# A change to a kernel

A Trainium2 kernel in Tile. Each change is traced through the code before it is run; then its result is given, and at the end why.

## The inputs

From the reference program:

~~~python
D_MODEL = 2048
BATCH = 1
SEQ = 512
DEPTH = 1
GDN_HEADS = 8
GDN_DK = 128
GDN_DV = 128
GDN_CONV = 4
GDN_CHUNK = 64
GDN_QK = GDN_HEADS * GDN_DK
GDN_V = GDN_HEADS * GDN_DV
GDN_CONV_CH = 2 * GDN_QK + GDN_V
SWA_HEADS = 16
SWA_KV_HEADS = 4
SWA_HEAD_DIM = 64
SWA_WINDOW = 128
SWA_BLOCK = 128
SWA_Q = SWA_HEADS * SWA_HEAD_DIM
SWA_KV = SWA_KV_HEADS * SWA_HEAD_DIM
REL_BUCKETS = 32
REL_MAX_DIST = 128
EPS = 1e-6
IN_SPLITS = (GDN_QK, GDN_QK, GDN_V, GDN_V, GDN_HEADS, GDN_HEADS,
             SWA_Q, SWA_KV, SWA_KV, SWA_Q, D_MODEL, D_MODEL)
IN_COLS = sum(IN_SPLITS)
kernel_name = "hybrid_gdn_swa_gated_merge_block"
_first_inputs = setup_inputs
_narrow_inputs = setup_inputs
~~~

The reference program's inputs, by name, type and shape:

~~~text
x: float32 [1, 512, 2048]
c: float32 [1, 2048]
w_ada: float32 [1, 2048, 6144]
b_ada: float32 [1, 6144]
norm_gain: float32 [1, 2048]
w_in: float32 [1, 2048, 10768]
conv_w: float32 [1, 4, 3072]
a_log: float32 [1, 8]
dt_bias: float32 [1, 8]
gdn_norm_gain: float32 [1, 128]
q_norm_gain: float32 [1, 64]
k_norm_gain: float32 [1, 64]
sinks: float32 [1, 16]
rel_bias: float32 [32, 16]
w_branch_gdn: float32 [1, 1024, 2048]
w_branch_swa: float32 [1, 1024, 2048]
w_out: float32 [1, 2048, 2048]
~~~

## The kernel

This version passes the check below. Parts that the changes do not touch are left out, as marked.

~~~python
from contextlib import ExitStack
import concourse.bass as bass
import concourse.tile as tile
from concourse import mybir
from concourse._compat import with_exitstack
F32 = mybir.dt.float32
F32R = mybir.dt.float32r
I32 = mybir.dt.int32
AF = mybir.ActivationFunctionType
ALU = mybir.AluOpType
AX = mybir.AxisListType
PSUM = bass.MemoryType.PSUM
DRAM = bass.MemoryType.DRAM
P = 128
T = 512
NT = T // P
D = 2048
KT = D // P
GH = 8
SH = 16
KVH = 4
HD = 64
EPS = 1e-6
QA, KA, VA, ZA, BA = 0, 1024, 2048, 3072, 4096
# ... lines 25 to 33 stand in the diff
    tc: tile.TileContext,
    x, c, w_ada, b_ada, norm_gain, w_in, conv_w, a_log, dt_bias, gdn_norm_gain,
    q_norm_gain, k_norm_gain, sinks, rel_bias, w_branch_gdn, w_branch_swa, w_out,
    cst, out,
):
    nc = tc.nc
    V, S, G, TE, SY = nc.vector, nc.scalar, nc.gpsimd, nc.tensor, nc.sync
    x, out = x[0], out[0]
    w_ada, w_in, w_out = w_ada[0], w_in[0], w_out[0]
    w_bg, w_bs = w_branch_gdn[0], w_branch_swa[0]
    kp = ctx.enter_context(tc.tile_pool(name="kp", bufs=1))
    hp = ctx.enter_context(tc.tile_pool(name="hp", bufs=1))
    wp = ctx.enter_context(tc.tile_pool(name="wp", bufs=3))
    sp = ctx.enter_context(tc.tile_pool(name="sp", bufs=1))
    tp = ctx.enter_context(tc.tile_pool(name="tp", bufs=2))
    pa = ctx.enter_context(tc.tile_pool(name="pa", bufs=4, space=PSUM))
    pq = ctx.enter_context(tc.tile_pool(name="pq", bufs=4, space=PSUM))
    dp = ctx.enter_context(tc.tile_pool(name="dp", bufs=1, space=DRAM))
    ctx.enter_context(tc.manual_schedule())
    uid = [0]
    def nm(s):
        uid[0] += 1
        return f"{s}_{uid[0]}"
    def s4(name, dt=F32):
        return sp.tile([P, 1024], dt, tag="s4", name=nm(name), bufs=NS4)
    def s2(name, dt=F32):
        return sp.tile([P, 512], dt, tag="s2", name=nm(name), bufs=NS2)
    def hslot(q, w, name, dt=F32):
        return hp.tile([P, 4, 512], dt, tag=f"h{q}{('hi', 'lo')[w]}", name=nm(name))
    def small(name, n, bufs=2):
        return tp.tile([P, n], F32, tag=f"{name}", name=nm(name), bufs=bufs)
    def side(name):
        return pq.tile([P, 512], F32, tag="side", name=nm(name))
    def acc(name):
        return pa.tile([P, 512], F32, tag="acc", name=nm(name))
    def v3(t, a):
        return t.rearrange("p (a n) -> p a n", a=a)
    def flat(t):
        return t.rearrange("p a n -> p (a n)")
    def bc(t, n):
# ... lines 74 to 91 stand in the diff
            if hf == 0:
                if t % 2 == 0:
                    x2 = v3(flat(hslot(2, t // 2, "x2")), 2)
                xx = x2[:, t % 2]
            else:
# ... lines 97 to 102 stand in the diff
    krow = s2("krow")[:, 0:HD]
    wab = s4("wab")
    def late_loads():
        SY.dma_start(rows[:, 0:8], a_log.broadcast_to([P, 8]))
        SY.dma_start(rows[:, 8:16], dt_bias.broadcast_to([P, 8]))
        SY.dma_start(rows[:, 16:32], sinks.broadcast_to([P, 16]))
        SY.dma_start(relb, rel_bias)
        SY.dma_start(gkrow, q_norm_gain.broadcast_to([P, HD]))
        SY.dma_start(krow, k_norm_gain.broadcast_to([P, HD]))
        SY.dma_start(v3(wab[:, 0:KT * 16], KT), w_in[:, BA:BA + 16].rearrange("(a p) n -> p a n", p=P))
    cols = kp.tile([P, 2, P], F32, name="cols")
# ... lines 114 to 122 stand in the diff
        V.tensor_scalar(tmp, xin, -1.0, 87.0, op0=ALU.mult, op1=ALU.min)
        S.activation(tmp, tmp, AF.Exp)
        V.tensor_scalar(tmp, tmp, 1.0, None, op0=ALU.add)
        V.reciprocal(o, tmp)
    cc = kp.tile([P, 2, 16], F32, name="cc")
    sigmoid(cc[:, 0], cols[:, 0, 0:16], cc[:, 1])
    V.tensor_tensor(cc[:, 0], cc[:, 0], cols[:, 0, 0:16], op=ALU.mult)
    ccol = cc[:, 0]
    def rsqrt(o, xin, n, scale, eps):
        v = small("rs_v", n)
        t = small("rs_t", n)
        V.tensor_scalar(v, xin, float(scale), float(eps), op0=ALU.mult, op1=ALU.add)
        V.tensor_scalar(t.bitcast(I32), v.bitcast(I32), 1, None, op0=ALU.logical_shift_right)
        V.tensor_scalar(o.bitcast(I32), t.bitcast(I32), -1, 0x5F3759DF, op0=ALU.mult, op1=ALU.add)
        for _ in range(3):
            V.tensor_tensor(t, o, o, op=ALU.mult)
            V.scalar_tensor_tensor(t, t, -0.5, v, op0=ALU.mult, op1=ALU.mult)
            V.scalar_tensor_tensor(o, t, 1.5, o, op0=ALU.add, op1=ALU.mult)
    def split(hi, lo, src, E=V):
        S.copy(hi, src)
        E.tensor_tensor(lo, src, hi.bitcast(F32), op=ALU.subtract)
    def mm3(o, whi, wlo, mhi, mlo, start, stop):
        TE.matmul(o, lhsT=whi, rhs=mhi, start=start, stop=False)
        TE.matmul(o, lhsT=whi, rhs=mlo, start=False, stop=False)
        TE.matmul(o, lhsT=wlo, rhs=mhi, start=False, stop=stop)
    units, halves = [], []
    raws, casts = {}, {}
    lanes = []
# ... lines 151 to 158 stand in the diff
            raws[u] = wp.tile([P, 1024], F32, tag="wraw", name=nm("wraw"), bufs=3)
# ... lines 160 to 171 stand in the diff
            s = run.s
            run.s += 1
            while ndma[0] < len(units) and ndma[0] <= halves[min(s + 2, len(halves) - 1)][0] + 1:
                w_dma(ndma[0])
                ndma[0] += 1
            w_cast(s + 2)
            for l_ in list(lanes):
                if next(l_, l_) is l_:
                    lanes.remove(l_)
            u, hf, mm, after = halves[s]
            mm(*casts.pop(s))
            if after:
                after()
    run.s = 0
    cons, rel, hot = [], [], []
    def consumer():
        while True:
            while rel:
# ... lines 190 to 195 left out
    hhi, hlo = [None] * 4, [None] * 4
    AB = kp.tile([P, 2, KT], F32, name="AB")
    ada_v = w_ada.rearrange("(a p) (s n) -> p a s n", p=P, s=3)
    NP = 64
    wada = {}
    def ada_dma(p):
        if p >= NP:
            return
        j, u = divmod(p, 8)
        if p < 40 and u < 4:
            if u % 2 == 0:
                ada_dma.w2 = v3(flat(hslot(3, u // 2, "wada")), 2)
            w = ada_dma.w2[:, u % 2]
        else:
            w = s4("wada")
        w = w.rearrange("p (k s n) -> p k s n", k=2, s=2)
# ... lines 212 to 274 stand in the diff
        st = {}
        def tap(s):
            wcol = (3 - s) * 24 + ct
            V.scalar_tensor_tensor(st["o"][:, s:], src[:, :T - s], cw[:, wcol:wcol + 1], st["o"][:, s:],
                                   op0=ALU.mult, op1=ALU.add)
        def a():
            st["o"] = o()
            S.activation(st["o"], src, AF.Copy, scale=cw[:, 3 * 24 + ct:3 * 24 + ct + 1])
            tap(1)
            tap(2)
        def b():
            tap(3)
            th = th_tile()
            S.activation(th, st["o"], AF.Tanh, scale=0.5)
            V.scalar_tensor_tensor(st["o"], th, 1.0, st["o"], op0=ALU.add, op1=ALU.mult)
        return [a, b]
    def silu2(o, src):
        th = th_tile()
        S.activation(th, src, AF.Tanh, scale=0.5)
        V.scalar_tensor_tensor(o, th, 1.0, src, op0=ALU.add, op1=ALU.mult)
    zd = dp.tile([4, P, 1024], F32, name="zd")
    oad = dp.tile([8, P, 1024], F32, name="oad")
    tgd = dp.tile([16, P, 1024], F32, name="tgd")
    class Group:
        def __init__(self, g):
            self.g = g
            self.kq, self.vT, self.zs = [None] * 4, [None] * 2, [None] * 2
            order = (KA, QA, ZA, VA)
            self.kinds = (0, 1, 3, 2)
            self.cols = [o + 512 * g + 256 * i for o in order for i in range(2)]
        def dst(self, kind, h):
            if kind == 2:
                if self.vT[h // 2] is None:
                    self.vT[h // 2] = v3(s4("vT"), 2)
                return self.vT[h // 2][:, h % 2]
            if self.kq[h] is None:
                self.kq[h] = v3(s4("kq"), 2)
            return self.kq[h][:, kind]
        def use(self, ci, m, src):
            h, kind = 2 * (ci % 2) + m, self.kinds[ci // 2]
            queue = hot if self.g else cons
            if kind == 3:
                def z():
                    if h % 2 == 0:
                        self.zs[h // 2] = v3(s4("zs"), 2)
                    silu2(self.zs[h // 2][:, h % 2], src)
                def put():
                    SY.dma_start(zd[2 * self.g + h // 2], flat(self.zs[h // 2]))
                queue.extend([z, put] if h % 2 else [z])
            else:
                queue.extend(conv_steps(lambda: self.dst(kind, h), src, self.cols[ci] // P + m))
    def plan_T(w, col, consume, nk=4, tiles=None):
        st = {}
        tiles = tiles or h_tile
        def mm(kq, hf):
            def f(hi, lo):
                if not st:
                    st["ac"] = [acc("acc") for _ in range(2)]
                for m in range(2):
                    ms = slice(m * P, (m + 1) * P)
                    for i in range(2):
                        k = kq * 4 + hf * 2 + i
                        mm3(st["ac"][m], hi[:, i, ms], lo[:, i, ms], *tiles(k), k == 0, k == 4 * nk - 1)
            return f
        def after():
            for m in range(2):
                consume(m, st["ac"][m])
# ... lines 342 to 348 stand in the diff
            def f(hi, lo):
                if not st:
                    while hot:
                        hot.pop(0)()
                    st["ac"] = [acc("acct") for _ in range(NT)]
                for t in range(NT):
                    tsl = slice(t * P, (t + 1) * P)
                    sh, sl = (z[:, tsl] for z in tile_of(k))
                    TE.matmul(st["ac"][t], lhsT=sh, rhs=hi[:, 0], start=(k == 0), stop=False)
                    TE.matmul(st["ac"][t], lhsT=sh, rhs=lo[:, 0], start=False, stop=False)
                    TE.matmul(st["ac"][t], lhsT=sl, rhs=hi[:, 0], start=False, stop=(k == KT - 1))
                    if k == KT - 1:
                        consume(t, st["ac"][t])
            return f
# ... lines 363 to 408 stand in the diff
    alr = kp.tile([P, P], F32R, name="alr")
    def hc(t):
        return t.rearrange("p (h c) -> p h c", h=GH)
    def gdn_gates():
        nw = KT * 16 + 112
        V.memset(wab[:, KT * 16:nw], 0.0)
        wabr = s4("wabr", F32R)
        wabh, wabl = wabr[:, 0:nw], wabr[:, 512:512 + nw]
        split(wabh, wabl, wab[:, 0:nw])
        S.copy(alr, alow)
        S.activation(rows[:, 0:8], rows[:, 0:8], AF.Exp)
        yield
        psab = side("ps_ab")
        for k in range(KT):
            q, r = divmod(k, 4)
            ws = slice(16 * k, 16 * k + P)
            mm3(psab, wabh[:, ws], wabl[:, ws], hhi[q][:, r], hlo[q][:, r], k == 0, k == KT - 1)
            if k % 4 == 3:
                yield
        abT = s2("abT")
        S.copy(abT[0:32], psab[0:32])
        yield
        psab = side("ps_abT")
        for t in range(NT):
            TE.transpose(psab[:, t * 32:t * 32 + 32], abT[0:32, t * P:(t + 1) * P], ident[0:32, 0:32])
        ab = kp.tile([P, NT, 16], F32, name="ab")
        S.copy(ab, v3(psab[:, 0:128], 4)[:, :, 0:16])
        abv = ab.rearrange("p c (w h) -> p w h c", w=2)
        yield
        V.tensor_copy(hc(t0), abv[:, 0])
        V.tensor_scalar(t1, t0, -1.0, 87.0, op0=ALU.mult, op1=ALU.min)
        S.activation(t1, t1, AF.Exp)
        V.tensor_tensor(hc(t0), abv[:, 1], rows[:, 8:16].unsqueeze(2).broadcast_to([P, GH, NT]), op=ALU.add)
        S.activation(t2, t0, AF.Abs)
        S.activation(t2, t2, AF.Exp, scale=-1.0)
        V.tensor_scalar(t1, t1, 1.0, None, op0=ALU.add)
        V.reciprocal(beta, t1)
        V.tensor_scalar(hbeta, beta, 0.5, None, op0=ALU.mult)
        V.tensor_scalar(t1, t0, 0.0, None, op0=ALU.max)
        V.tensor_scalar(t3, t2, 2.0, None, op0=ALU.add)
        V.reciprocal(t3, t3)
        V.tensor_tensor(t2, t2, t3, op=ALU.mult)
        V.tensor_tensor(t3, t2, t2, op=ALU.mult)
        yield
        V.tensor_scalar(t0, t3, 2.0 / 19, 2.0 / 17, op0=ALU.mult, op1=ALU.add)
        for n in (15, 13, 11, 9, 7, 5, 3, 1):
            V.tensor_tensor(t0, t0, t3, op=ALU.mult)
            V.tensor_scalar(t0, t0, 2.0 / n, None, op0=ALU.add)
        V.tensor_tensor(t0, t0, t2, op=ALU.mult)
        V.tensor_tensor(t0, t0, t1, op=ALU.add)
        V.scalar_tensor_tensor(hc(gg), hc(t0), -1.0, rows[:, 0:8].unsqueeze(2).broadcast_to([P, GH, NT]),
                               op0=ALU.mult, op1=ALU.mult)
        gh = s2("gh", F32R)
        S.copy(gh[:, 0:32], gg)
        V.tensor_tensor(t0, gg, gh[:, 0:32].bitcast(F32), op=ALU.subtract)
# ... lines 464 to 466 left out
        psg = side("ps_g")
        for i, m in enumerate((uincl, alow, ones)):
            TE.matmul(psg[:, i * 32:(i + 1) * 32], lhsT=m, rhs=gg, start=True, stop=True)
        S.activation(flat(gv[:, 3:6]), psg[:, 0:96], AF.Exp)
        yield
    def gdn_group(gr):
        g, kq, vT = gr.g, gr.kq, gr.vT
        hs = slice(16 * g, 16 * g + 16)
# ... lines 475 to 478 left out
        def decay(c_):
            ugt = s4("ug", F32R)
            ug = ugt.rearrange("p (w h n) -> p w h n", w=2, h=4)
            for w, t in ((0, t1), (1, t0)):
                G.tensor_tensor(ug[:, w], uincl.unsqueeze(1).broadcast_to([P, 4, P]),
                                bc(g3(gs(t))[:, :, c_], P), op=ALU.mult)
            return ugt
        def decay2(ugt):
            psd = side("ps_dec")
            for w in range(2):
                TE.matmul(psd, lhsT=alr, rhs=ugt[:, w * 512:(w + 1) * 512], start=(w == 0), stop=(w == 1))
            dec = s2("dec")
            S.activation(dec, psd, AF.Exp)
            d3 = v3(dec, 4)
            G.affine_select(d3, d3, pattern=[[0, 4], [1, P]], compare_op=ALU.is_ge, fill=0.0,
# ... lines 494 to 496 left out
        ss = small("ss", 32)
        junkp = tp.tile([P, P], F32, tag="junkp", name=nm("junkp"), bufs=1)
        for h in range(4):
            for w in range(2):
                pt = side("ps_tok")
                for c_ in range(NT):
                    TE.transpose(pt[:, c_ * P:(c_ + 1) * P], kq[h][:, w, c_ * P:(c_ + 1) * P], ident)
                for c_ in range(NT):
                    S.activation(junkp, pt[:, c_ * P:(c_ + 1) * P], AF.Square,
                                 accum_out=ss[:, w * 16 + h * 4 + c_:w * 16 + h * 4 + c_ + 1])
# ... lines 507 to 509 left out
                elif i >= 3:
# ... lines 511 to 514 left out
        rsqrt(flat(rr[:, 0:2]), ss, 32, 1.0, 4 * EPS)
        rk, rq, bk, nbe, kd = (rr[:, i] for i in range(5))
        V.tensor_scalar(rq, rq, P ** -0.5, None, op0=ALU.mult)
        V.tensor_tensor(bk, gs(beta), rk, op=ALU.mult)
        V.scalar_tensor_tensor(nbe, bk, -1.0, gs(eG), op0=ALU.mult, op1=ALU.mult)
        V.tensor_tensor(kd, gs(ekd), rk, op=ALU.mult)
        yield
        la = []
        Ln = [v3(s4("Ln"), 8) for _ in range(2)]
        for c_ in range(NT + 1):
            if c_ < NT:
                cs_ = slice(c_ * P, (c_ + 1) * P)
                l4 = s4("la").rearrange("p (h w n) -> p h w n", h=4, w=2)
                la.append(l4)
                for hp_ in range(2):
                    pk = side("ps_kk")
                    for i in range(2):
                        h = 2 * hp_ + i
                        TE.matmul(pk[:, i * 256:(i + 1) * 256], lhsT=kq[h][:, 0, cs_], rhs=kq[h][:, :, cs_],
# ... lines 534 to 540 left out
            if c_ > 0:
                p_ = c_ - 1
                pt = side("ps_L")
                for h in range(4):
                    TE.transpose(pt[:, h * P:(h + 1) * P], la[p_][:, h, 0], ident)
                for h in range(4):
                    S.activation(Ln[p_ // 2][:, (p_ % 2) * 4 + h], pt[:, h * P:(h + 1) * P], AF.Copy,
                                 scale=bk[:, h * 4 + p_:h * 4 + p_ + 1])
                G.memset(la[p_][:, :, 0], 0.0)
# ... lines 550 to 555 left out
        G.memset(Xb[0:B6], 0.0)
        G.memset(Xb[0:B6, 0:1024:33], 1.0)
        for b in range(4):
            for a in range(2):
                SY.dma_start(
                    scr[0, b * 16 + a * 8:b * 16 + a * 8 + 8].rearrange("c (i j) -> i c j", i=32),
                    Ln[a][32 * b:32 * b + 32, :, 32 * b:32 * b + 32])
        G.dma_start(Lb[0:B6], scr[0])
        for _ in range(WAIT):
            yield
        cost = 0.0
        for j in range(31):
# ... lines 568 to 572 left out
            V.tensor_tensor(Xb3[0:B6, j + 1:, 0:m], Xb3[0:B6, j + 1:, 0:m], t3_, op=ALU.subtract)
            cost += 2 * (70 + n * m / 0.96)
            if cost > SOLVE:
                cost = 0.0
                yield
        G.dma_start(scr[1], Xb[0:64])
        XN = s4("XN")
        xn = v3(XN[:, 0:512], 16)
        for b in range(4):
            G.dma_start(XN[32 * b:32 * b + 32, 0:512].rearrange("p (c n) -> p c n", c=16),
# ... lines 583 to 587 left out
        for _ in range(WAIT + 1):
# ... lines 589 to 659 left out
        st = None
# ... lines 661 to 709 left out
        for h in range(4):
            for c_ in range(NT):
                S.activation(junkp, kv[h][:, 1, c_ * P:(c_ + 1) * P], AF.Square,
                             accum_out=os_[:, h * 4 + c_:h * 4 + c_ + 1])
            if h % 2:
                yield
        V.tensor_tensor(os_, os_, rq, op=ALU.mult)
        V.tensor_tensor(os_, os_, rq, op=ALU.mult)
        f = small("of", 16)
        rsqrt(f, os_, 16, 1.0 / P, EPS)
        V.tensor_tensor(f, f, rq, op=ALU.mult)
# ... lines 721 to 766 left out
    def swa_keys():
# ... lines 768 to 796 left out
        yield from turn_keys(kTl)
    obT = []
    class Attn:
        def __init__(self, g):
            self.g = g
        def norm(self):
            g = self.g
            rsqrt(flat(rs_[:, 4 * g:4 * g + 4]), flat(sq[:, 4 * g:4 * g + 4]), 16, 1.0 / HD, EPS)
            self.qhl = [s4("qhl", F32R).rearrange("p (t h w d) -> p t h w d", t=2, h=4, w=2) for _ in range(2)]
        def prep(self, ts):
            g = self.g
            for t in ts:
# ... lines 809 to 812 left out
                S.copy(qv[:, :, 0], q3)
                V.tensor_tensor(qv[:, :, 1], q3, qv[:, :, 0].bitcast(F32), op=ALU.subtract)
        def load(self):
            self.bias = v3(s4("bias"), 4)
            SY.dma_start(self.bias, bass.AP(vecd.tensor, vecd.offset + (4 * self.g) * P * 384 + 127,
                                            [[383, P], [P * 384, 4], [1, 256]]))
        def turn_q(self, i):
            if i == 0:
                self.qT = []
            self.qT.append(v3(s4("qT", F32R), 2))
            for h in (2 * i, 2 * i + 1):
                pt = side("ps_qT")
                for t in range(NT):
                    TE.transpose(pt[:, t * P:(t + 1) * P],
                                 self.qhl[t // 2][:, t % 2, h].rearrange("p w d -> p (w d)").bitcast(F32), ident)
                S.copy(self.qT[i][:, h % 2], pt)
        def logits(self, n):
            g = self.g
            pl = [side("ps_l") for _ in range(2)]
            k0 = max(n - 1, 0) * P
            n0 = 128 if n == 0 else 0
            for h in range(4):
                o = pl[h // 2][:, (h % 2) * 256:(h % 2) * 256 + 256]
                qs = self.qT[h // 2][:, h % 2, n * P:(n + 1) * P]
                TE.matmul(o, lhsT=qs, rhs=kTh[g // 2][:, g % 2, k0:k0 + 256], start=True, stop=False)
                TE.matmul(o, lhsT=qs, rhs=kTl[g // 2][:, g % 2, k0:k0 + 256], start=False, stop=True)
            pe = v3(s4("pe"), 4)
            mx = tp.tile([P, 5, 4], F32, tag="mx", name=nm("mx"), bufs=4)
            for h in range(4):
                o = pl[h // 2][:, (h % 2) * 256:(h % 2) * 256 + 256 - n0]
                V.tensor_tensor_reduce(pe[:, h, n0:], o, self.bias[:, h, n0:],
                                       1.0, -3e38, op0=ALU.add, op1=ALU.max, accum_out=mx[:, 0, h:h + 1])
# ... lines 845 to 847 left out
            V.tensor_tensor(mx[:, 4], sk, mx[:, 2], op=ALU.add)
            return pe, mx
        def soft(self, n, pe, mx):
            n0 = 128 if n == 0 else 0
            for h in range(4):
                S.activation(pe[:, h, n0:], pe[:, h, n0:], AF.Exp, bias=mx[:, 2, h:h + 1],
                             accum_out=mx[:, 3, h:h + 1])
            S.activation(mx[:, 4], mx[:, 4], AF.Exp)
        def turn(self, n, pe):
            pT = {}
            for kb in range(1 if n == 0 else 0, 2):
                pt = side("ps_pT")
                for h in range(4):
                    TE.transpose(pt[:, h * P:(h + 1) * P], pe[:, h, kb * P:(kb + 1) * P], ident)
                pT[kb] = s2("pT")
                if kb:
                    S.copy(pT[kb], pt)
# ... lines 865 to 867 left out
        def values(self, n, pT, mx):
            g = self.g
            V.tensor_tensor(mx[:, 3], mx[:, 3], mx[:, 4], op=ALU.add)
            V.reciprocal(mx[:, 3], mx[:, 3])
            V.tensor_scalar(mx[:, 3], mx[:, 3], 0.5, None, op0=ALU.mult)
            if n == 0:
                self.osb = s4("osb").rearrange("p (t n) -> p t n", t=NT)
            pv = side("ps_pv")
            for h in range(4):
                for kb in pT:
                    t = n - 1 + kb
                    TE.matmul(pv[:, h * HD:(h + 1) * HD], lhsT=pT[kb][:, h * P:(h + 1) * P],
# ... lines 880 to 883 left out
        def finish(self):
            ob = obT[self.g]
            for i in range(2):
                pt = side("ps_obT")
                for n in range(NT):
                    TE.transpose(pt[:, n * P:(n + 1) * P], self.osb[:, n, i * P:(i + 1) * P], ident)
                V.tensor_tensor(ob[:, i], pt, ob[:, i], op=ALU.mult)
        def store(self):
            SY.dma_start(oad[4 + self.g], flat(obT[self.g]))
    def swa_attend():
        heads = [Attn(g) for g in range(4)]
        prep = []
        for g in range(4):
            a_ = heads[g]
            prep.append([a_.norm, lambda a_=a_: a_.prep((0, 1)), lambda a_=a_: a_.prep((2, 3)),
                         a_.load, lambda a_=a_: a_.turn_q(0), lambda a_=a_: a_.turn_q(1)])
# ... lines 900 to 902 left out
        st = {}
        NI = 16
        todo = []
        for i in range(NI + 3):
            if 0 <= i - 3 < NI:
                g, n = divmod(i - 3, 4)
# ... lines 909 to 911 left out
            if i < NI:
                g, n = divmod(i, 4)
# ... lines 914 to 917 left out
            if 0 <= i - 2 < NI:
                g, n = divmod(i - 2, 4)
                st[i - 2, "pT"] = heads[g].turn(n, st[i - 2, "pe"][0])
            if 0 <= i - 1 < NI:
                g, n = divmod(i - 1, 4)
                heads[g].soft(n, *st[i - 1, "pe"])
            for _ in range(2):
# ... lines 925 to 927 left out
        while todo:
            todo.pop(0)()
            yield
    def plan_z(g):
        zsb = []
        def consume(m, a):
            def step():
                if m == 0:
                    zsb.append(v3(s4("zsb"), 2))
                silu2(zsb[0][:, m], a)
                if m == 1:
                    obT.append(zsb[0])
            hot.append(step)
        plan_T(w_in, ZB + 256 * g, consume)
    def plan_gl(ph, m2):
        st = {}
        def consume(m, a):
            def step():
                if m == 0:
                    st["t"] = v3(s4("tg"), 2)
                S.activation(st["t"][:, m], a, AF.Tanh, scale=0.5)
            def put():
                SY.dma_start(tgd[ph * 8 + m2], flat(st["t"]))
            hot.extend([step, put] if m else [step])
        plan_T(w_in, (GLB if ph else GLA) + 256 * m2, consume)
    opair = {}
    def load_branches():
        for i in range(8):
            o_ = s4("oT")
            SY.dma_start(o_, oad[i])
            yield
            yield
            h_, l_ = s4("oh", F32R), s4("ol", F32R)
            for hf in range(2):
                hs = slice(hf * 512, (hf + 1) * 512)
                split(h_[:, hs], l_[:, hs], o_[:, hs])
                yield
            opair[i] = (v3(h_, 2), v3(l_, 2))
    mh, ml = [None] * 4, [None] * 4
    def plan_y(m2):
        tg, ac = {}, {}
        def tiles(ph):
            def f(k):
                h_, l_ = opair[4 * ph + k // 2]
# ... lines 972 to 980 stand in the diff
                def step():
                    V.scalar_tensor_tensor(tg[ph][:, m], tg[ph][:, m], 1.0, a, op0=ALU.add, op1=ALU.mult)
                def merge():
                    V.tensor_tensor(tg[0][:, m], tg[0][:, m], tg[1][:, m], op=ALU.add)
                    q, r = divmod(2 * m2 + m, 4)
                    if r == 0:
                        mh[q] = hslot(q, 0, "mh", F32R)
                        ml[q] = hslot(q, 1, "ml", F32R)
                    split(mh[q][:, r], ml[q][:, r], tg[0][:, m])
                hot.extend([step, merge] if ph else [step])
            return f
# ... lines 992 to 1002 stand in the diff
            ga = s2("ga")
            bg = s2("bg")[0:1]
            SY.dma_start(bg, b_ada[:, 2 * D + ch * 512:2 * D + (ch + 1) * 512])
            us = {}
            def load(ku):
                us[ku] = v3(s4("wgate"), 2)
                SY.dma_start(us[ku], w_ada[ku * 256:(ku + 1) * 256, 2 * D + ch * 512:2 * D + (ch + 1) * 512]
                             .rearrange("(a p) n -> p a n", p=P))
            load(0)
            yield
            load(1)
            yield
            for ku in range(8):
                if ku + 2 < 8:
                    load(ku + 2)
                for i in range(2):
                    k = 2 * ku + i
                    if k == 0:
                        V.tensor_scalar(ga, us[ku][:, i], ccol[:, k:k + 1], None, op0=ALU.mult)
                    else:
                        V.scalar_tensor_tensor(ga, us[ku][:, i], ccol[:, k:k + 1], ga, op0=ALU.mult, op1=ALU.add)
                del us[ku]
                yield
            V.tensor_tensor(ga[0:1], ga[0:1], bg, op=ALU.add)
# ... lines 1027 to 1033 stand in the diff
        return mh[k // 4][:, k % 4], ml[k // 4][:, k % 4]
    def plan_out(ch):
        csl = slice(ch * 512, (ch + 1) * 512)
        xo = []
        def load():
            for i in range(2):
# ... lines 1040 to 1046 stand in the diff
                V.tensor_tensor(y, y, xo[t // 2][:, t % 2], op=ALU.add)
                SY.dma_start(out[t * P:(t + 1) * P, csl], y)
            if ch == 3:
                step()
                step2()
            else:
                rel.append(step)
# ... lines 1054 to 1064 stand in the diff
        plan_T(w_in, col, lambda m, a, ci=ci: g1.use(ci, m, a))
    n_g1 = len(halves)
    for m2 in range(8):
        plan_gl(0, m2)
    n_gla = len(halves)
    for ch in (2, 0, 1):
        plan_swa(ch)
    n_swa = len(halves)
    for g in range(4):
        plan_z(g)
    for m2 in range(8):
        plan_gl(1, m2)
    n_glb = len(halves)
    for m2 in range(8):
        plan_y(m2)
# ... lines 1080 to 1119 stand in the diff
    run(n_start - 8)
    V.scalar_tensor_tensor(gkrow, gkrow, HD ** -0.5, krow, op0=ALU.mult, op1=ALU.mult)
    def gdn_all():
        yield from gdn_gates()
        while cons:
            yield
        yield from gdn_group(g0)
        while run.s < n_g1 + 5:
            yield
        yield from gdn_group(g1)
        yield from swa_bias()
        while run.s < n_swa + 2 or cons:
            yield
        yield from swa_attend()
        yield from load_branches()
    def keys_lane():
        while run.s < n_gla + 18 or cons:
            yield
        yield from swa_keys()
    def gate_lane():
        while run.s < n_glb + 2:
            yield
        yield from gate_all()
    lanes.append(gdn_all())
    lanes.append(keys_lane())
    lanes.append(gate_lane())
    run(n_glb - run.s)
    while len(lanes) > 2:
        for l_ in list(lanes[1:2]):
            if next(l_, l_) is l_:
                lanes.remove(l_)
    run(len(halves) - run.s)
    while rel or hot or cons:
        (rel or hot or cons).pop(0)()
_INS = ["x", "c", "w_ada", "b_ada", "norm_gain", "w_in", "conv_w", "a_log", "dt_bias", "gdn_norm_gain",
        "q_norm_gain", "k_norm_gain", "sinks", "rel_bias", "w_branch_gdn", "w_branch_swa", "w_out"]
def _constants():
# ... lines 1157 to 1159 left out
    cst = np.zeros((128, 640), np.float32)
    cst[:, 0:128] = r[:, None] == r[None, :]
    cst[:, 128:256] = r[:, None] <= r[None, :]
    cst[:, 256:384] = r[:, None] > r[None, :]
    cst[:, 384:512] = 1.0
    for t in range(128):
# ... lines 1166 to 1170 left out
        cst[b, 512 + t] = 1.0
    return cst
def kernel(**inputs):
    import numpy as np
    import concourse.bacc as bacc
    from concourse.bass_utils import run_bass_kernel_spmd
    nc = bacc.Bacc("TRN2", target_bir_lowering=False, num_devices=1)
    arrays, args = {}, []
    for name in _INS:
        a = np.ascontiguousarray(inputs[name])
        arrays[f"in_{name}_dram"] = a
        args.append(nc.dram_tensor(f"in_{name}_dram", a.shape, mybir.dt.from_np(a.dtype), kind="ExternalInput").ap())
    cst = _constants()
    arrays["in_cst_dram"] = cst
    args.append(nc.dram_tensor("in_cst_dram", cst.shape, F32, kind="ExternalInput").ap())
    args.append(nc.dram_tensor("out_0_dram", (1, T, D), F32, kind="ExternalOutput").ap())
# ... lines 1187 to 1190 left out
~~~

## The check

Each version is built for the chip and then run in the instruction-level simulator with its race detector on. The run must end, and the outputs must be finite and agree with the reference within bounds. A version can fail by a data race, a semaphore race, a deadlock, NaN or inf, wrong values, a read of memory that it has not written, or a refusal by the build. The simulator fills memory that was never written with NaN and refuses most reads of bytes that still belong to an earlier tile. Tile gives a tile its slot at its first write; tiles of one tag take their slots in the order in which the code first writes them, while other ready work may be reordered; a deadlock over slots is found when the kernel is built.

## Change 1, to the kernel above

~~~diff
--- before.py
+++ after.py
@@ -25,9 +25,10 @@
 QB, KB, ZB, GLA, GLB = 4112, 5136, 5648, 6672, 8720
 NEG = -1e30
 NS4, NS2 = 22, 6
-LEAD, PRE = 8, 4
-WAIT, SOLVE, POOL = 3, 1300.0, 64
-ADA = [(0, 1, 2, 3), (0, 1, 2, 3), (7,)]
+EARLY = 1
+WAIT, SOLVE, POOL = 3, 1300.0, 500
+STAGES = ((0, 2), (2, 2), (4, 4), (8, 4), (12, 4))
+ADA = ["VATVATVT", "VAVTVAVT", "VAVAVAVV"]
 @with_exitstack
 def tile_hybrid_block(
     ctx: ExitStack,
@@ -74,18 +75,21 @@
         return t.unsqueeze(len(t.shape)).broadcast_to([*t.shape, n])
     vecs = v3(s4("vecs")[:, 0:256], 2)
     V.memset(vecs, 0.0)
+    cs = kp.tile([P, 640], F32, name="cs")
     S.dma_start(vecs[0:16, 0], c[0].rearrange("(a n) -> a n", n=P))
-    cs = kp.tile([P, 640], F32, name="cs")
-    S.dma_start(cs, cst)
+    S.dma_start(cs[:, 0:128], cst[:, 0:128])
+    S.dma_start(vecs[16:32, 0], norm_gain[0].rearrange("(a n) -> a n", n=P))
+    S.dma_start(vecs[32:80, 0], b_ada[0].rearrange("(a n) -> a n", n=P))
+    S.dma_start(vecs[80:81, 0], gdn_norm_gain)
+    S.dma_start(vecs[0:96, 1], conv_w[0].rearrange("t (a n) -> (t a) n", n=P))
+    S.dma_start(cs[:, 128:640], cst[:, 128:640])
     ident = cs[:, 0:128]
     uincl = cs[:, 128:256]
     alow = cs[:, 256:384]
     ones = cs[:, 384:512]
     onehot = cs[0:32, 512:640]
-    S.dma_start(vecs[16:32, 0], norm_gain[0].rearrange("(a n) -> a n", n=P))
-    S.dma_start(vecs[32:80, 0], b_ada[0].rearrange("(a n) -> a n", n=P))
-    S.dma_start(vecs[80:81, 0], gdn_norm_gain)
-    S.dma_start(vecs[0:96, 1], conv_w[0].rearrange("t (a n) -> (t a) n", n=P))
+    one = kp.tile([P, 1], F32, name="one")
+    V.memset(one, 1.0)
     xt = [[None, None] for _ in range(NT)]
     for hf in range(2):
         for t in range(NT):
@@ -97,6 +101,12 @@
                 xx = s4("x")
             SY.dma_start(xx, x[t * P:(t + 1) * P, hf * 1024:(hf + 1) * 1024])
             xt[t][hf] = xx
+    xss = kp.tile([P, 2, NT], F32, name="xss")
+    junk = v3(flat(hslot(1, 0, "junk")), 2)
+    def square(hf, t):
+        S.activation(junk[:, 0], xt[t][hf], AF.Square, accum_out=xss[:, hf, t:t + 1])
+    for t in range(NT):
+        square(0, t)
     rows = kp.tile([P, 32], F32, name="rows")
     relb = kp.tile([32, 16], F32, name="relb")
     gkrow = kp.tile([P, HD], F32, name="gkrow")
@@ -114,9 +124,8 @@
     ps = side("ps_cols")
     for i in range(2):
         TE.transpose(ps[:, i * P:(i + 1) * P], vecs[:, i], ident)
-    S.copy(flat(cols), ps[:, 0:256])
+    V.tensor_copy(flat(cols), ps[:, 0:256])
     gains = cols[:, 0, 16:32]
-    b_sh, b_sc = cols[:, 0, 32:48], cols[:, 0, 48:64]
     cw = cols[:, 1]
     ghalf = kp.tile([P, 1], F32, name="ghalf")
     def sigmoid(o, xin, tmp):
@@ -151,8 +160,19 @@
     def unit(src, a):
         units.append((src, a))
         return len(units) - 1
-    def half(u, hf, mm, after=None):
-        halves.append((u, hf, mm, after))
+    def half(u, view, mm, after=None):
+        halves.append((u, view, mm, after))
+    def before(s, f):
+        u, view, mm, after = halves[s]
+        def g(hi, lo):
+            f()
+            mm(hi, lo)
+        halves[s] = (u, view, g, after)
+    def by_rows(a, hf):
+        return lambda raw: v3(raw, a)[:, hf * (a // 2):(hf + 1) * (a // 2)]
+    def by_cols(a, hf):
+        n = 512 // a
+        return lambda raw: v3(raw, a)[:, :, hf * n:(hf + 1) * n]
     def w_dma(u):
         if u < len(units):
             src, a = units[u]
@@ -160,12 +180,13 @@
             SY.dma_start(v3(raws[u], a), src.rearrange("(a p) n -> p a n", p=P))
     def w_cast(s):
         if s < len(halves):
-            u, hf = halves[s][:2]
+            u, view = halves[s][:2]
             hi = wp.tile([P, 512], F32R, tag="whi", name=nm("whi"), bufs=4)
             lo = wp.tile([P, 512], F32R, tag="wlo", name=nm("wlo"), bufs=4)
-            split(hi, lo, raws[u][:, hf * 512:(hf + 1) * 512], G if s < POOL else V)
-            a = units[u][1] // 2
-            casts[s] = (v3(hi, a), v3(lo, a))
+            src = view(raws[u])
+            hi, lo = v3(hi, src.shape[1]), v3(lo, src.shape[1])
+            split(hi, lo, src, G if s < POOL else V)
+            casts[s] = (hi, lo)
     ndma = [0]
     def run(n):
         for _ in range(n):
@@ -212,63 +233,81 @@
         for s_ in range(2):
             SY.dma_start(w[:, :, s_], ada_v[:, 2 * u:2 * u + 2, s_, 256 * j:256 * j + 256])
         wada[p] = w
-    def ada_steps(lead):
+    def ada_steps():
         for j in range(8):
-            on_pe = ADA[min(j, 2)]
+            who = ADA[min(j, 2)]
             ps = side("ps_mod")
-            accd = None
-            npe = len(on_pe)
+            pe = [u for u in range(8) if who[u] == "T"]
+            acc_, px = {}, []
+            def add(E, t, col):
+                if E == "V":
+                    if E in acc_:
+                        V.scalar_tensor_tensor(acc_[E], t, col, acc_[E], op0=ALU.mult, op1=ALU.add)
+                    else:
+                        acc_[E] = v3(s2("accv"), 2)
+                        V.tensor_scalar(acc_[E], t, col, None, op0=ALU.mult)
+                else:
+                    if E not in acc_:
+                        acc_[E] = v3(s2("acca"), 2)
+                        S.activation(acc_[E], t, AF.Copy, scale=col)
+                    else:
+                        S.activation(t, t, AF.Copy, scale=col)
+                        G.tensor_tensor(acc_[E], acc_[E], t, op=ALU.add)
             for u in range(8):
-                ada_dma(8 * j + u + lead)
                 w = wada.pop(8 * j + u)
-                if u in on_pe:
+                if u in pe:
                     for s_ in range(2):
                         for b in range(2):
-                            col = (s_ * 2 + b) * 8 + on_pe.index(u)
+                            col = (s_ * 2 + b) * 8 + pe.index(u)
                             for i in range(2):
                                 k = 2 * u + i
                                 TE.matmul(ps[:, col:col + 1], lhsT=w[:, i, s_, b * P:(b + 1) * P],
                                           rhs=ccol[:, k:k + 1], start=(i == 0), stop=(i == 1))
                 else:
                     for i in range(2):
-                        k = 2 * u + i
-                        if accd is None:
-                            accd = v3(s2("accd"), 2)
-                            V.tensor_scalar(accd, w[:, i], ccol[:, k:k + 1], None, op0=ALU.mult)
-                        else:
-                            V.scalar_tensor_tensor(accd, w[:, i], ccol[:, k:k + 1], accd,
-                                                   op0=ALU.mult, op1=ALU.add)
-                if u < 7:
-                    yield
-            px = []
-            for i in range(2):
-                k = 2 * j + i
-                px.append(side("ps_xT"))
-                hfk, kk = divmod(k * P, 1024)
-                for t in range(NT):
-                    TE.transpose(px[i][:, t * P:(t + 1) * P], xt[t][hfk][:, kk:kk + P], ident)
-            yield
+                        add(who[u], w[:, i], ccol[:, 2 * u + i:2 * u + i + 1])
+                if u > 3:
+                    ada_dma(8 * j + u + 8)
+                elif u % 2:
+                    ada_dma(8 * j + u + 7)
+                    ada_dma(8 * j + u + 8)
+                if u == 5:
+                    for i in range(2):
+                        k = 2 * j + i
+                        px.append(side("ps_xT"))
+                        hfk, kk = divmod(k * P, 1024)
+                        for t in range(NT):
+                            TE.transpose(px[i][:, t * P:(t + 1) * P], xt[t][hfk][:, kk:kk + P], ident)
+                if u == 6 and "A" in acc_:
+                    V.tensor_tensor(acc_["V"], acc_["V"], acc_["A"], op=ALU.add)
+                if j == 1 and u % 2 == 1:
+                    S.activation(xt[u // 2][1], xt[u // 2][1], AF.Copy, scale=xr[:, u // 2:u // 2 + 1])
+                yield
+            npe = len(pe)
             for s_ in range(2):
                 for b in range(2):
                     col = (s_ * 2 + b) * 8 + npe
-                    TE.matmul(ps[:, col:col + 1], lhsT=accd[:, s_, b * P:(b + 1) * P], rhs=ones[:, 0:1],
+                    TE.matmul(ps[:, col:col + 1], lhsT=acc_["V"][:, s_, b * P:(b + 1) * P], rhs=one,
                               start=True, stop=True)
             md = small("md", 4)
             V.tensor_reduce(md, ps[:, 0:32].rearrange("p (a n) -> p a n", n=8)[:, :, 0:npe + 1],
                             axis=AX.X, op=ALU.add)
             ks = slice(2 * j, 2 * j + 2)
-            V.tensor_tensor(AB[:, 1, ks], md[:, 0:2], b_sh[:, ks], op=ALU.add)
-            V.tensor_tensor(AB[:, 0, ks], md[:, 2:4], b_sc[:, ks], op=ALU.add)
-            V.scalar_tensor_tensor(AB[:, 0, ks], AB[:, 0, ks], 1.0, gains[:, ks], op0=ALU.add, op1=ALU.mult)
+            V.tensor_tensor(AB[:, :, ks], v3(md, 2), cols[:, 0, 32:64].rearrange("p (w k) -> p w k", w=2)[:, :, ks],
+                            op=ALU.add)
+            V.scalar_tensor_tensor(AB[:, 1, ks], AB[:, 1, ks], 1.0, gains[:, ks], op0=ALU.add, op1=ALU.mult)
             q, r = divmod(2 * j, 4)
             if r == 0:
                 hhi[q] = hslot(q, 0, "hhi", F32R)
                 hlo[q] = hslot(q, 1, "hlo", F32R)
             for i in range(2):
                 k = 2 * j + i
+                a_, b_ = AB[:, 1, k:k + 1], AB[:, 0, k:k + 1]
                 hf = s2("hf")
-                S.activation(hf, px[i], AF.Identity, scale=AB[:, 0, k:k + 1], bias=AB[:, 1, k:k + 1])
-                split(hhi[q][:, r + i], hlo[q][:, r + i], hf)
+                S.activation(hhi[q][:, r + i], px[i], AF.Identity, scale=a_, bias=b_)
+                V.tensor_scalar(hf, px[i], a_, b_, op0=ALU.mult, op1=ALU.add)
+                V.tensor_tensor(hlo[q][:, r + i], hf, hhi[q][:, r + i].bitcast(F32), op=ALU.subtract)
+            yield
     def th_tile():
         return tp.tile([P, T], F32, tag="th", name=nm("th"), bufs=2)
     def conv_steps(o, src, ct):
@@ -342,7 +381,7 @@
         for kq in range(nk):
             u = unit(w[kq * 512:(kq + 1) * 512, col:col + 256], 4)
             for hf in range(2):
-                half(u, hf, mm(kq, hf), after if kq == nk - 1 and hf == 1 else None)
+                half(u, by_rows(4, hf), mm(kq, hf), after if kq == nk - 1 and hf == 1 else None)
     def plan_tok(w, col, tile_of, consume):
         st = {}
         def mm(k):
@@ -363,46 +402,51 @@
         for ku in range(8):
             u = unit(w[ku * 256:(ku + 1) * 256, col:col + 512], 2)
             for hf in range(2):
-                half(u, hf, mm(2 * ku + hf))
+                half(u, by_rows(2, hf), mm(2 * ku + hf))
     def h_tile(k):
         q, r = divmod(k, 4)
         return hhi[q][:, r], hlo[q][:, r]
     g0, g1 = Group(0), Group(1)
     part = {}
     def plan_start():
-        for q in range(4):
+        last = len(STAGES) - 1
+        for si, (k0, nk) in enumerate(STAGES):
             for cp in range(0, 8, 2):
-                us, st = {}, {}
-                def mm(ci, hf, q=q, st=st):
+                st = {}
+                def mm(ci, ks, st=st, k0=k0, nk=nk):
                     def f(hi, lo):
                         if ci not in st:
                             st[ci] = [acc("acc0") for _ in range(2)]
                         for m in range(2):
                             ms = slice(m * P, (m + 1) * P)
-                            for i in range(2):
-                                k = 2 * hf + i
-                                mm3(st[ci][m], hi[:, i, ms], lo[:, i, ms], hhi[q][:, k], hlo[q][:, k],
-                                    k == 0, k == 3)
+                            for i, k in enumerate(ks):
+                                mm3(st[ci][m], hi[:, i, ms], lo[:, i, ms], *h_tile(k), k == k0, k == k0 + nk - 1)
                     return f
-                def after(ci, q=q, st=st):
+                def after(ci, si=si, st=st):
                     def f():
                         def step():
-                            if q == 0:
+                            if si == 0:
                                 part[ci] = v3(s4("part"), 2)
                             for m in range(2):
-                                if q == 0:
+                                if si == 0:
                                     S.copy(part[ci][:, m], st[ci][m])
                                 else:
                                     V.tensor_tensor(part[ci][:, m], st[ci][m], part[ci][:, m], op=ALU.add)
-                                if q == 3:
+                                if si == last:
                                     g0.use(ci, m, part[ci][:, m])
                         rel.append(step)
                     return f
-                for ci in (cp, cp + 1):
-                    us[ci] = unit(w_in[q * 512:(q + 1) * 512, g0.cols[ci]:g0.cols[ci] + 256], 4)
-                order = ((cp, 0), (cp + 1, 0), (cp, 1), (cp + 1, 1))
-                for ci, hf in order:
-                    half(us[ci], hf, mm(ci, hf), after(ci) if hf else None)
+                ks = slice(k0 * P, (k0 + nk) * P)
+                if nk == 2:
+                    u = unit(w_in[ks, g0.cols[cp]:g0.cols[cp] + 512], 2)
+                    for i in range(2):
+                        half(u, by_cols(2, i), mm(cp + i, (k0, k0 + 1)), after(cp + i))
+                else:
+                    us = [unit(w_in[ks, g0.cols[cp + i]:g0.cols[cp + i] + 256], 4) for i in range(2)]
+                    for hf in range(2):
+                        for i in range(2):
+                            half(us[i], by_rows(4, hf), mm(cp + i, (k0 + 2 * hf, k0 + 2 * hf + 1)),
+                                 after(cp + i) if hf else None)
     gv = kp.tile([P, 10, 32], F32, name="gv")
     beta, hbeta, gg, eG, ekd, egl = (gv[:, i] for i in range(6))
     t0, t1, t2, t3 = (gv[:, 6 + i] for i in range(4))
@@ -972,9 +1016,11 @@
                 return h_[:, k % 2], l_[:, k % 2]
             return f
         def load():
+            both = v3(flat(hslot(3, m2 % 2, "tg")), 2) if m2 < 6 else None
             for ph in range(2):
-                tg[ph] = v3(s4("tg"), 2)
-                SY.dma_start(flat(tg[ph]), tgd[ph * 8 + m2])
+                t = both[:, ph] if m2 < 6 else s4("tg")
+                tg[ph] = v3(t, 2)
+                G.dma_start(t, tgd[ph * 8 + m2])
         def consume(ph):
             def f(m, a):
                 ac[ph, m] = a
@@ -992,11 +1038,7 @@
         first = len(halves)
         plan_T(w_bg, 256 * m2, consume(0), nk=2, tiles=tiles(0))
         plan_T(w_bs, 256 * m2, consume(1), nk=2, tiles=tiles(1))
-        u, hf, mm, after = halves[first]
-        def mm_load(hi, lo):
-            load()
-            mm(hi, lo)
-        halves[first] = (u, hf, mm_load, after)
+        before(first - 2, load)
     gates = {}
     def gate_all():
         for ch in range(4):
@@ -1027,7 +1069,7 @@
             yield
             pg = side("ps_gate")
             TE.matmul(pg, lhsT=ones, rhs=ga, start=True, stop=True)
-            gates[ch] = s4("gb")[:, 0:512]
+            gates[ch] = s2("gb")
             S.activation(gates[ch], pg, AF.Copy, scale=0.5)
             yield
     def m_tile(k):
@@ -1040,7 +1082,7 @@
                 xo.append(v3(s4("xo"), 2))
                 SY.dma_start(xo[i], x[i * 256:(i + 1) * 256, csl].rearrange("(t p) n -> p t n", p=P))
         def fin(t, a):
-            y = s2("y")
+            y = s4("y")[:, 0:512]
             def step():
                 V.tensor_tensor(y, a, gates[ch], op=ALU.mult)
             def step2():
@@ -1054,11 +1096,7 @@
                 cons.append(step2)
         first = len(halves)
         plan_tok(w_out, ch * 512, m_tile, fin)
-        u, hf, mm, after = halves[first]
-        def mm_load(hi, lo):
-            load()
-            mm(hi, lo)
-        halves[first] = (u, hf, mm_load, after)
+        before(first, load)
     plan_start()
     n_start = len(halves)
     for ci, col in enumerate(g1.cols):
@@ -1080,40 +1118,42 @@
     n_y = len(halves)
     for ch in range(4):
         plan_out(ch)
-    xss = kp.tile([P, 2, NT], F32, name="xss")
-    for p in range(4):
+    for p in range(8):
         ada_dma(p)
-    for hf in range(2):
-        for t in range(NT):
-            junk = s4("junk")
-            S.activation(junk, xt[t][hf], AF.Square, accum_out=xss[:, hf, t:t + 1])
-    ada = ada_steps(LEAD)
-    for p in range(4, LEAD):
-        ada_dma(p)
+    for t in range(NT):
+        square(1, t)
+    xs = small("xs", NT)
+    xr = kp.tile([P, NT], F32, name="xr")
+    ada = ada_steps()
     next(ada)
-    xs = small("xs", NT)
     V.tensor_tensor(xs, xss[:, 0], xss[:, 1], op=ALU.add)
-    xr = small("xr", NT)
     rsqrt(xr, xs, NT, 1.0 / D, EPS)
     for t in range(NT):
         S.activation(xt[t][0], xt[t][0], AF.Copy, scale=xr[:, t:t + 1])
     V.tensor_scalar(ghalf, cols[:, 0, 80:81], 0.5, None, op0=ALU.mult)
-    for _ in range(7):
+    for _ in range(6):
         next(ada)
-    for t in range(NT):
-        S.activation(xt[t][1], xt[t][1], AF.Copy, scale=xr[:, t:t + 1])
-    next(ada)
     w_dma(0)
     w_dma(1)
     ndma[0] = 2
+    next(ada)
     w_cast(0)
     w_cast(1)
     next(ada)
     lanes.append(consumer())
-    for _ in range(PRE):
-        next(ada)
     def start_lane():
-        yield from ada
+        need, t = [], 0
+        for k0, nk in STAGES:
+            need += [t] if nk == 2 else [t, t + 2]
+            t += 4 * nk
+        done, t0 = 9, run.s
+        while done < 72:
+            t = run.s - t0 + 1
+            want = max(9 + (9 * j) * (t / max(need[j] - EARLY, 1) if t < need[j] - EARLY else 1) for j in range(1, 8))
+            while done < min(72, want - 1e-6):
+                next(ada)
+                done += 1
+            yield
     lanes.append(start_lane())
     run(8)
     late_loads()
~~~

### Trace

1. Diff by hunk.
- Constants: `POOL` 64 to 500, `STAGES`, three `ADA` strings.
- Preamble: DMAs reordered, `cs` loaded in two pieces, new `one`, `xss`, and `junk` on tag `h1hi`; squares of x hoisted.
- `cols` copied by V; `b_sh`, `b_sc` gone.
- `half`/`before`/`by_rows`/`by_cols`/`w_cast`: views of `wraw`.
- `ada_steps`: work split over V, A plus Pool, and PE; `AB` order swapped; hi written straight from PSUM.
- `plan_start`: five stages.
- `plan_y`: `tg` on tags `h3hi`/`h3lo` for m2<6, loaded on G two halves early.
- `gates` from s4 to s2, `y` from s2 to s4.
- Tail: eight `ada_dma`, new pacing lane.

2. Preamble. `vecs` is zeroed before its DMAs. Both `cs` pieces cover 0:640. `one` is memset by V before any matmul reads it. `junk` is [P,2,1024]; `junk[:, 0]` takes the square of a [P,1024] x tile. The next `h1hi` tile is `hhi[1]`, first written at j=2, after `square(1,3)`. The `x2` tiles on h2 are read by transposes for k=0..7 (j=0..3); `hhi[2]` comes at j=4. No overlap.

3. wada slots. Eight tiles are loaded first. At u=1, `ada_dma(8j+8)` and `(8j+9)` rewrite `h3hi` after w0 and w1 were read; u=3 does the same for `h3lo`; u=4..7 each load one after reading one. The last h3 use is p=35, read at j=4, and `hhi[3]` is written at j=6. s4 peak from j=5: 8 wada + 4 x + 8 part + 1 wab = 21 of 22; x goes at j=7, u=5, and kq is written only in the last stage. It fits.

4. ada arithmetic. j=0 "VATVATVT": T at 2,5,7, V at 0,3,6, A at 1,4. V starts at u=0 and A at u=1, so both accumulators exist at u=6, and no A follows u=6 in any string. For j>=2, u=7 is V and lands after the merge. PSUM columns: npe=3,2,0, reduction over 0:npe+1, all written. Does `start=True` clear another open group in that bank? The Trainium skill's PSUM page says it clears bits and not data, and each pair (i=0, i=1) is adjacent on PE, so finished columns keep their data. Closed. `md` order is shift,shift,scale,scale; `v3(md,2)` adds to cols 32:64, so `AB[:,0]` is shift and `AB[:,1]` scale; `a_`, `b_` match.

5. `hhi` is written by S and `hf` by V from the same `px`; lo = hf − hi absorbs any last-bit difference. S and V on one PSUM bank are serialised by Tile. `px` and `ps` take 3 of 4 side slots; for j>=2 `ps` is first written after `px`, which no count disturbs. s2: accv, acca, hf and krow fit in 6. Pool operands `acc_`, `t`, `src`, `hi`, `lo` are all SBUF, as they must be.

6. Scaling of x. `xr` is written after the first `next(ada)`, and `xt[t][0]` scaled before the transposes at u=5 of j=0. `xt[.][1]` is scaled at j=1, u=1,3,5,7; first transposed at j=4. Good.

7. Pacing. Each j yields 9 times; 1+6+1+1 = 9 nexts complete j=0 before `run`. `need` = [0,8,16,18,32,34,48,50]. At half s, t=s+1, so j finishes by half need[j]−2, before its use at need[j]: half 8 uses k=2,3 (j=1), half 18 uses k=6,7 (j=3), half 50 k=14,15. The 72nd next ends on the last yield, so no StopIteration.

8. Views. Stage nk=2: raw [P,2,512], `by_cols` gives [P,2,256] for 256 columns; `cols[cp+1] = cols[cp]+256`. `by_rows(4)` gives [P,2,256]; `by_rows(2)` [P,1,512]. `wraw` has 3 slots: at s=2 `w_dma(3)` reuses unit 0, whose casts 0 and 1 were issued. Stage sums: `k == k0` starts and `k == k0+nk-1` stops; `part` is first copied at si=0 and added later.

9. Half counts: start 64, g1 128, gla 192, swa 240, z 272, n_glb 336, y 400, out 464. So `POOL`=500 puts every lo cast on G.

10. Riskiest: `before(first - 2, load)` for m2=0 sits at half 334 and writes `h3hi`, still held by `hhi[3]`, which halves 334 and 335 read (kq=3, k=12..15). Question: does Pool, stopped at this DMA, hold up PE? Casts 334 and 335 were issued at halves 332 and 333, cast 336 at 334 before the load; only cast 337 queues behind, and half 335 does not need it. PE therefore completes 335, `hhi[3]` is released, Pool goes on. The old code already wrote a new `h3hi` wada tile ahead of the printed readers of the previous one, but the cycle test rests on the queue orders above. A lane at half 335 whose PE op needs new Pool work would matter; parts of `swa_attend` are left out. `load_branches` splits on V.

11. Later tg. m2=1 takes `h3lo` at 342, after `hlo[3]` died. m2=2..5 follow the merge of m2−2. `mh[3]`, `ml[3]` come at m2=6, when tg is in s4. `tgd[8]` was finished by half 282, `tgd[15]` shortly after 336 and is read at 390. s4: opair 16; the gate lane takes 12 calls per ch, its last wgate read at n_glb+46, just before the m2=6 load; 16+2+2 = 20.

12. s2 in the gate lane: gates 0..2, ga, bg and gates[3] make 6 of 6; the attention lane is drained before it, and `y` has left s2. The fourth gate is written after the matmul reads `ga`. No cycle; `y` in s4 has room once opair is dead.

13. Forecast: no fault follows from the printed lines. The riskiest access is the m2=0 `G.dma_start` into `h3hi`, closed by casts 334/335 preceding it on Pool. Remaining doubt lies in hidden lane lines. A pass is expected.

Verdict before the run: it passes the check (chance of passing: 82 in 100).

### Result

The version passed the check.

## Why change 1 passed

A near version deadlocked:

~~~text
DeadlockException: Deadlock detected!
Tile wada_46_295 (needed by I-296, InstDMACopy from kernel.py::235) is waiting for a slot of tag 'h3hi' of pool 'hp' (bufs=1); all of that tag's slots are held by wada_20_167.
Tile acc0_77_452 (needed by I-454, InstMatmult from kernel.py::155) is waiting for a slot of tag 'acc' of pool 'pa' (bufs=4); all of that tag's slots are held by acc0_61_372, acc0_62_373, acc0_70_417, acc0_71_418.
If the tiles on a line above must be live at the same time, raise bufs= for their tag or give some of them another tag.
  line 1224, in kernel: with tile.TileContext(nc) as tc:
~~~

From that version to this one:

~~~diff
--- before.py
+++ after.py
@@ -26,5 +26,4 @@
 NEG = -1e30
 NS4, NS2 = 22, 6
-LEAD = 8
 EARLY = 1
 WAIT, SOLVE, POOL = 3, 1300.0, 500
@@ -235,5 +234,5 @@
             SY.dma_start(w[:, :, s_], ada_v[:, 2 * u:2 * u + 2, s_, 256 * j:256 * j + 256])
         wada[p] = w
-    def ada_steps(lead):
+    def ada_steps():
         for j in range(8):
             who = ADA[min(j, 2)]
@@ -249,12 +248,11 @@
                         V.tensor_scalar(acc_[E], t, col, None, op0=ALU.mult)
                 else:
-                    S.activation(t, t, AF.Copy, scale=col)
                     if E not in acc_:
-                        acc_[E] = t
+                        acc_[E] = v3(s2("acca"), 2)
+                        S.activation(acc_[E], t, AF.Copy, scale=col)
                     else:
-                        G.tensor_tensor(t, t, acc_[E], op=ALU.add)
-                        acc_[E] = t
+                        S.activation(t, t, AF.Copy, scale=col)
+                        G.tensor_tensor(acc_[E], acc_[E], t, op=ALU.add)
             for u in range(8):
-                ada_dma(8 * j + u + lead)
                 w = wada.pop(8 * j + u)
                 if u in pe:
@@ -269,4 +267,9 @@
                     for i in range(2):
                         add(who[u], w[:, i], ccol[:, 2 * u + i:2 * u + i + 1])
+                if u > 3:
+                    ada_dma(8 * j + u + 8)
+                elif u % 2:
+                    ada_dma(8 * j + u + 7)
+                    ada_dma(8 * j + u + 8)
                 if u == 5:
                     for i in range(2):
@@ -1116,5 +1119,5 @@
     for ch in range(4):
         plan_out(ch)
-    for p in range(LEAD):
+    for p in range(8):
         ada_dma(p)
     for t in range(NT):
@@ -1122,5 +1125,5 @@
     xs = small("xs", NT)
     xr = kp.tile([P, NT], F32, name="xr")
-    ada = ada_steps(LEAD)
+    ada = ada_steps()
     next(ada)
     V.tensor_tensor(xs, xss[:, 0], xss[:, 1], op=ALU.add)
~~~

The easiest place to break is the reuse of `h3hi` for streamed weights: tag `h3hi` has one slot. In the passing code `ada_dma(8 * j + u + 7)` runs only at odd u, after `wada.pop` and the reads of both halves of the old tile. The new `v3(s2("acca"), 2)` lets the running sum leave the weight tile at once.

The near version called `ada_dma(8 * j + u + lead)` before `wada.pop`. Counting `nm` calls gives `wada_20` as p=8 and `wada_46` as p=16, so I-296 was issued at j=1, u=0, ahead of every read of `wada_20`. There `acc_[E] = t` also kept the sum inside w1, half of `wada_20`. With "VAVTVAVT" the Pool add at u=5 was its last reader.

The deciding rule, from the message, is that a tile's first write waits until the slot's holder is released. The rest is likely: weight DMAs queue behind I-296 on SY, and the readers and the `acc0` drains wait behind those DMAs. The message does not print which queue closes the cycle. The parent made the same early request at j=0 to j=3 and passed, but its sum was an s2 tile added to on V, so no Pool add read a weight tile. Its lo casts of the 64 start halves ran on Pool too, so they do not set it apart here.

On a chip. No chip run of this version is shown, and a pass in the simulator leaves that open.

The trace in hindsight. Step 3 gave one half of the protection, by placing each `h3hi` and `h3lo` reload after both reads. It did not mention the separate `acca` tile, the other half of the protection, which step 5 only counts among the s2 tiles.

The recounts agree: 9 steps per j, 64 start halves, `n_glb` 336, npe 3, 2 and 0, 21 of 22 s4 slots. Steps 10 to 12 leaned on left-out attention, consumer and plan lines, and the pass settles their open doubts about slots and queue order for this build: the `tg` load at half 334, the gate tiles in s2, and every lo cast on Pool.

To carry over. When streamed loads reuse a single-slot tag, check that each reload is issued after every reader of the old tile, or that no remaining reader waits for work behind the reload, and count as readers the adds to a running sum that still lives in that tile.
